# A change to a kernel

A Trainium2 kernel in raw Bass. Each change is traced through the code before it is run; then its result is given, and at the end why.

## The inputs

From the reference program:

~~~python
D_MODEL = 1024
BATCH = 1
SEQ = 512
DEPTH = 1
DEC_BATCH = 1
DEC_SEQ = 32
PAST_LEN = 128
CHUNK = 64
Q_BLOCK = 128
H_A = 8
DH_A = 64
WA = H_A * DH_A
H_B = 8
DK_B = 64
DV_B = 128
QK_B = H_B * DK_B
V_B = H_B * DV_B
CONV_W = 4
CONV_DIM = 2 * QK_B + V_B
N_GROUPS = 4
EXPERTS_PER_GROUP = 8
N_EXPERTS = N_GROUPS * EXPERTS_PER_GROUP
TOP_K = 2
D_EXPERT = 512
MOE_BLOCK = 128
EPS = 1e-6
IN_SPLITS = (WA, WA, WA, H_A, QK_B, QK_B, V_B, H_B, H_B, V_B, D_MODEL, D_MODEL)
D_IN = 3 * WA + H_A + 2 * QK_B + V_B + 2 * H_B + V_B + 2 * D_MODEL
kernel_name = "fox_gdn_hier_moe_streaming_step"
_drawn_inputs = setup_inputs
def setup_inputs(seed: int = 0) -> dict:
    key = jax.random.key(seed)
    ks = jax.random.split(key, 32)
    f32 = jnp.float32
    L = DEPTH
    def nrm(k, shape, scale):
        return jax.random.normal(k, shape, f32) * scale
    def gain(k, shape):
        return 1.0 + 0.05 * jax.random.normal(k, shape, f32)
    dt = jnp.exp(jax.random.uniform(ks[13], (L, H_B), f32, math.log(0.001), math.log(0.1)))
    return {
        "x_prompt": nrm(ks[0], (BATCH, SEQ, D_MODEL), 1.0),
        "x_sample": nrm(ks[1], (DEC_BATCH, DEC_SEQ, D_MODEL), 1.0),
        "cache_fox_k": nrm(ks[2], (L, DEC_BATCH, PAST_LEN, H_A, DH_A), 1.0),
        "cache_fox_v": nrm(ks[3], (L, DEC_BATCH, PAST_LEN, H_A, DH_A), 1.0),
        "cache_fox_logf": jax.nn.log_sigmoid(1.0 + jax.random.normal(ks[4], (L, DEC_BATCH, PAST_LEN, H_A), f32)),
        "state_gdn": nrm(ks[5], (L, DEC_BATCH, H_B, DK_B, DV_B), 0.1),
        "state_gdn_conv": nrm(ks[6], (L, DEC_BATCH, CONV_W - 1, CONV_DIM), 1.0),
        "g_mix": gain(ks[7], (L, D_MODEL)),
        "w_in": nrm(ks[8], (L, D_MODEL, D_IN), D_MODEL ** -0.5),
        "b_f": 1.0 + 0.1 * jax.random.normal(ks[9], (L, H_A), f32),
        "g_qnorm": gain(ks[10], (L, DH_A)),
        "g_knorm": gain(ks[11], (L, DH_A)),
        "w_conv": nrm(ks[12], (L, CONV_W, CONV_DIM), CONV_W ** -0.5),
        "a_log": jnp.log(jax.random.uniform(ks[14], (L, H_B), f32, 1.0, 16.0)),
        "dt_bias": dt + jnp.log(-jnp.expm1(-dt)),
        "g_onorm": gain(ks[15], (L, DV_B)),
        "b_gate": nrm(ks[16], (L, 2 * D_MODEL), 0.1),
        "w_br_a": nrm(ks[17], (L, WA, D_MODEL), WA ** -0.5),
        "w_br_b": nrm(ks[18], (L, V_B, D_MODEL), V_B ** -0.5),
        "w_out": nrm(ks[19], (L, D_MODEL, D_MODEL), D_MODEL ** -0.5),
        "g_ffn": gain(ks[20], (L, D_MODEL)),
        "w_grp": nrm(ks[21], (L, D_MODEL, N_GROUPS), D_MODEL ** -0.5),
        "b_grp": nrm(ks[22], (L, N_GROUPS), 0.01),
        "w_exp": nrm(ks[23], (L, D_MODEL, N_EXPERTS), D_MODEL ** -0.5),
        "b_exp": nrm(ks[24], (L, N_EXPERTS), 0.01),
        "w_e1": nrm(ks[25], (L, N_EXPERTS, D_MODEL, D_EXPERT), D_MODEL ** -0.5),
        "w_e3": nrm(ks[26], (L, N_EXPERTS, D_MODEL, D_EXPERT), D_MODEL ** -0.5),
        "w_e2": nrm(ks[27], (L, N_EXPERTS, D_EXPERT, D_MODEL), D_EXPERT ** -0.5),
    }
def setup_inputs(seed=0):
    import zlib
    import numpy as np
    out = dict(_drawn_inputs(seed))
    spreads = {}
    factors = {'b_grp': 2.777, 'b_exp': 4.275}
    for name, (base, spread) in spreads.items():
        noise = np.random.default_rng([zlib.crc32(name.encode()), seed]).standard_normal(out[name].shape)
        drawn = base * np.exp(spread * noise) if base else spread * noise
        out[name] = __import__('jax').numpy.asarray(drawn.astype(out[name].dtype))
    for name, factor in factors.items():
        out[name] = (out[name] * factor).astype(out[name].dtype)
    return out
~~~

## The kernel

This version passes the check below. Parts that the changes do not touch are left out, as marked.

~~~python
from contextlib import ExitStack
import concourse.bass as bass
from concourse import mybir
DT = mybir.dt
F32, F32R, I32, U32 = DT.float32, DT.float32r, DT.int32, DT.uint32
ALU = mybir.AluOpType
ACT = mybir.ActivationFunctionType
AX = mybir.AxisListType
D = 1024
KD = D // 128
NS, NP = 32, 512
NT = NS + NP
HALF = NT // 2
TILES = [(0, NS)] + [(NS + 128 * i, 128) for i in range(NP // 128)]
# ... lines 15 to 21 left out
NE, GROUPS, PER_GROUP, FE = 32, 4, 8, 512
# ... lines 23 to 26 left out
RING = 3
# ... lines 28 to 31 left out
NEG = -1e30
# ... lines 33 to 47 left out
class Marks:
    def __init__(self, sem, names):
        self.sem, self.at, self.made = sem, {n: i + 1 for i, n in enumerate(names)}, 0
    def mark(self, ins, name):
        self.made += 1
        assert self.at[name] == self.made, (name, self.at[name], self.made)
        return ins.then_inc(self.sem, 1)
    def wait(self, eng, name):
        eng.wait_ge(self.sem, self.at[name])
class Chain:
    def __init__(self, eng, sem, start=0):
        self.eng, self.sem, self.n = eng, sem, start
# ... lines 60 to 63 left out
class Kernel:
    def __init__(self, nc, ins, outs):
        self.nc, self.i, self.o = nc, ins, outs
        self.top = ExitStack()
        self.live, self.at, self.filled = [], {}, {}
    def sb(self, name, shape, dt=F32, ctx=None, high=False):
        size = 4
        for n in shape[1:]:
            size *= n
        size = -(-size // 32) * 32
        low, top = -(-self.nc.sbuf_base // 32) * 32, self.nc.sbuf_top // 32 * 32
        at = top - size if high else low
        for a, b in sorted(self.live, reverse=high):
            if (at >= b) if high else (at + size <= a):
                break
            at = min(at, a - size) if high else max(at, b)
        assert low <= at <= top - size, (name, size, sorted(self.live))
        span = (at, at + size)
        self.live.append(span)
        (ctx or self.top).callback(self.live.remove, span)
        self.at[name] = at
        return self.nc.alloc_sbuf_tensor_at(name, shape, dt, offset=at)
    def over(self, name, shape, dt, of, skip=0):
        return self.nc.alloc_sbuf_tensor_at(name, shape, dt, offset=self.at[of] + skip)
    def within(self, name, shape, dt, of, room):
# ... lines 89 to 93 left out
        assert self.filled[of] <= room, (name, self.filled[of])
        return self.over(name, shape, dt, of, skip)
    def sem(self, name, ctx=None):
        s = self.nc.alloc_semaphore(name=name)
        if ctx is None:
            self.stage_sems.append(s)
        return s
    def run(self, part):
        self.stage_sems = []
        with ExitStack() as self.stage:
            part(self)
        self.nc.clear_and_free_semaphores(self.stage_sems)
        self.nc.all_engine_barrier()
    def marks(self, name, names):
        return Marks(self.sem(name), list(names))
    def chain(self, eng, which):
        c = self.chains.get(which)
        if c is None:
            c = self.chains[which] = Chain(eng, self.sem("own_" + which, self.top))
        c.eng = eng
        return c
def build(nc, ins, outs):
    k = Kernel(nc, ins, outs)
    k.chains = {}
    with k.top:
        for which in ("vector", "scalar"):
            k.chain(None, which)
# ... lines 121 to 126 stand in the diff
        scratch = lambda name, *shape: nc.dram_tensor("g_" + name, list(shape), F32).ap()
        k.p_inverse, k.p_flipped = scratch("p_inverse", 128, 1024), scratch("p_flipped", 128, 1024)
        k.s_blocks, k.s_inverse = scratch("s_blocks", H, 1024), scratch("s_inverse", H, 1024)
        k.mt_rows, k.at_rows = scratch("mt_rows", 128, 4 * H, 128), scratch("at_rows", 128, 4 * H, 128)
        k.vz = scratch("values_gates", 12, 128, NT)
        tail = k.top.enter_context(ExitStack())
        rows = k.top.enter_context(ExitStack())
        with ExitStack() as mixer:
# ... lines 135 to 138 left out
            conv_ctx = mixer.enter_context(ExitStack())
            k.conv_ctx = conv_ctx
            k.fox_ctx, k.triu_ctx = mixer.enter_context(ExitStack()), mixer.enter_context(ExitStack())
            with ExitStack() as k.stream_ctx:
# ... lines 143 to 156 left out
                k.first_stream = Stream(k, "cv", chunks, k.stream_ctx, emptier, k.top,
                                        lambda c, h: k.bank[h if c > NCC else 2 * (c % 2) + h],
                                        lambda c: c - 1 if c > NCC else c - 2)
                with ExitStack() as k.start_ctx:
                    k.run(start)
                    k.run(convolved_projections)
                k.run(delta_net)
                conv_ctx.close()
                k.ybh = k.sb("yb_hi", [128, H, NT], F32R, k.yb_ctx)
                k.ybl = k.over("yb_lo", [128, H, NT], F32R, "conv_v")
                k.rows["yb"] = (k.ybh, k.ybl)
                attention(k)
                k.yb_ctx.close()
                k.sb("late", [128, 2 * KD * NT + 2 * KD * 512], F32, tail)
                k.mp = k.over("mix_prompt", [128, 4, 2, KD, 128], F32R, "late", 0)
# ... lines 172 to 178 stand in the diff
def start(k):
    nc, i = k.nc, k.i
    k.head_ones = k.sb("head_ones", [128, 128], F32, k.mixer)
    k.triu = k.sb("triu", [128, 512], F32, k.triu_ctx)
# ... lines 183 to 203 left out
    filled, ints, done, early = (k.sem("const_" + n) for n in ("filled", "ints", "done", "early"))
    k.small_in, k.hist_in = k.sem("small_in", k.top), k.sem("hist_in", k.top)
    x_loaded = [k.sem(f"x_loaded{t}") for t in range(5)]
    gain, zeroed = k.sem("nt_gain"), k.sem("nt_zeroed")
    rms = k.sem("nt_rms")
    normed = k.sem("nt_normed")
    moved = k.sem("nt_moved")
    hi_done = k.sem("nt_hi")
    lo_done = k.sem("nt_lo")
    with nc.Block() as block:
        @block.vector
        def _(v):
# ... lines 216 to 218 left out
            nc.vector.memset(k.striu[:], 1.0).then_inc(early, 1)
# ... lines 220 to 231 left out
            def normalise(t):
                c0, n = TILES[t]
                v.wait_ge(rms, t + 1)
                c(nc.vector.reciprocal(rr[0:n, t:t + 1], rt[0:n, t:t + 1]))
                if t >= 2:
                    v.wait_ge(moved, t - 1)
                nc.vector.scalar_tensor_tensor(out=xn[0:n, t % 2, :], in0=x[0:n, t, :], scalar=rr[0:n, t:t + 1],
                                               in1=g_mix[0:n, :], op0=ALU.mult, op1=ALU.mult).then_inc(normed, 1)
            v.wait_ge(gain, 16)
# ... lines 241 to 252 left out
        def _(g):
            g.wait_ge(early, 1)
# ... lines 255 to 258 left out
            g.memset(k.first_stream.raw[:, 0], 0.0).then_inc(zeroed, 1)
# ... lines 260 to 262 left out
            g.affine_select(out=k.later_neg[:], in_=k.later_neg[:], compare_op=ALU.is_ge, fill=NEG, base=0,
                            pattern=[[1, 128]], channel_multiplier=-1).then_inc(done, 1)
            g.affine_select(out=k.causal_neg[:], in_=k.causal_neg[:], compare_op=ALU.is_ge, fill=NEG, base=0,
# ... lines 266 to 278 left out
        def _(sp):
            for t, (c0, n) in enumerate(TILES):
                src = i["x_sample"][0] if t == 0 else i["x_prompt"][0, 128 * (t - 1):128 * t, :]
                sp.dma_start(x[0:n, t, :], src).then_inc(x_loaded[t], 16)
                if t == 0:
                    sp.dma_start(g_mix[:], i["g_mix"].broadcast_to([128, D])).then_inc(gain, 16)
            sp.wait_ge(zeroed, 1)
# ... lines 286 to 289 left out
            with nc.allow_non_contiguous_dma(reason="small parameters"):
# ... lines 291 to 303 left out
                for dst, src in loads:
                    sp.dma_start(dst, src).then_inc(k.small_in, 16)
                k.small_loads = 16 * len(loads)
        @block.scalar
        def _(a):
            c = k.chain(a, "scalar")
            a.wait_ge(early, 1)
            def squares(t):
# ... lines 312 to 314 left out
                nc.scalar.activation(rt[0:n, t:t + 1], stat[0:n, 0, t:t + 1], ACT.Sqrt, bias=k.eps[0:n, :],
                                     scale=1.0 / D).then_inc(rms, 1)
            def high(t):
                c0, n = TILES[t]
                a.wait_ge(moved, t + 1)
# ... lines 320 to 334 left out
        def _(pe):
            pe.wait_ge(ints, 1)
            for t, (c0, n) in enumerate(TILES):
# ... lines 338 to 343 left out
                last.then_inc(moved, 1)
# ... lines 345 to 357 left out
class Stream:
# ... lines 359 to 374 left out
        before = sum(1 for j in range(c) if self.emptier[j] == self.emptier[c])
        eng.wait_ge(self.emptied_of(c), 2 * before + h + 1)
    def load(self, sp, c):
# ... lines 378 to 380 left out
        for dst0, src in srcs:
            w = src.shape[-1]
            sp.dma_start(self.raw[:, c % RAWS, 0:nk, dst0:dst0 + w], src).then_inc(self.loaded[c % RAWS], 16)
    def loads_of(self, c):
        return 16 * sum(len(self.chunks[j][0]) for j in range(c % RAWS, c + 1, RAWS))
    def ahead(self, a, c, h):
# ... lines 387 to 403 left out
    def part(self, pe, c, h, d):
# ... lines 405 to 410 left out
        cols = slice(h * HALF, (h + 1) * HALF)
# ... lines 412 to 427 left out
        self.parts, at = {}, 0
# ... lines 429 to 439 left out
def convolved_projections(k):
# ... lines 441 to 445 left out
    with ExitStack() as ctx:
# ... lines 447 to 455 left out
        logged, rows, turned, copied = (k.sem("sm_" + n) for n in ("logged", "rows", "turned", "copied"))
# ... lines 457 to 468 left out
        with nc.Block() as block:
            @block.sync
            def _(sp):
# ... lines 472 to 479 left out
                sp.wait_ge(copied, 1)
# ... lines 481 to 492 left out
            def _(pe):
                for d in range(KD):
                    s.part(pe, 0, 1, d)
                for c in range(NCC):
                    s.product(pe, c + 1)
                    if c == 4:
# ... lines 499 to 502 left out
                        last.then_inc(turned, 1)
                    if c in group_at:
                        pe.wait_ge(copied, 1)
# ... lines 506 to 539 left out
            def _(v):
# ... lines 541 to 553 left out
                for c in range(NCC):
# ... lines 555 to 559 left out
                    if c == 5:
                        v.wait_ge(turned, 1)
                        c_(nc.vector.tensor_copy(k.smt[:, 1:5, :], k.bank[4][:, 0:384].rearrange("p (t m) -> p t m", t=4)))
                        nc.vector.tensor_copy(k.smt[0:NS, 0, :], k.bank[5][0:NS, 0:96]).then_inc(copied, 1)
# ... lines 564 to 581 left out
class Norms:
    def __init__(self, k, name, items, sq, rt, pairs):
        self.k, self.items, self.sq, self.rt, self.pairs = k, items, sq, rt, pairs
        self.nsq, self.nrt, self.npairs = sq.shape[1], rt.shape[1], len(pairs)
        self.squared, self.summed, self.logged, self.rooted, self.scaled = (
            k.sem(f"{name}_{n}") for n in ("squared", "summed", "logged", "rooted", "scaled"))
    def square(self, g, j):
# ... lines 589 to 592 left out
        self.k.nc.gpsimd.tensor_tensor(self.sq[:, j % self.nsq, :], T[:, c, :], T[:, c, :], ALU.mult).then_inc(self.squared, 1)
    def sums(self, pe, group):
        for j in group:
            pe.wait_ge(self.squared, j + 1)
# ... lines 597 to 634 left out
def delta_net(k):
# ... lines 636 to 652 left out
    with ExitStack() as ctx:
        sb = lambda name, shape, dt=F32: k.sb("g_" + name, shape, dt, ctx)
# ... lines 655 to 680 left out
        sem = lambda name: k.sem("g_" + name)
# ... lines 682 to 686 left out
        zeroed, unit, blocks_in, solved, flipped, back = (sem(n) for n in ("zeroed", "unit", "blocks_in", "solved", "flipped", "back"))
# ... lines 688 to 707 left out
        V, Ub, O, J = B[0:2], B[2], B[3:5], B[5]
        before, after = lambda t: S[:, (t + 1) % 2], lambda t: S[:, t % 2]
        cols = lambda t: slice(TILES[t][0], TILES[t][0] + TILES[t][1])
# ... lines 711 to 716 left out
        with nc.Block() as block:
            @block.sync
            def _(sp):
# ... lines 720 to 746 left out
                for r in range(1, 5):
                    for w, made, rows_out, gone in ((0, mt_m, k.mt_rows, mt_out), (1, at_m, k.at_rows, at_out)):
                        for a in A:
                            made.wait(sp, (r, a))
# ... lines 751 to 766 left out
                sp.wait_ge(zeroed, 2)
# ... lines 768 to 1028 left out
            def _(v):
# ... lines 1030 to 1053 left out
                for r in R:
                    w = width(r)
                    for a in A:
# ... lines 1057 to 1059 left out
                        for u in P4:
                            h, t, o = heads(r, a)[u], tiles(r)[u], slice(u * w, u * w + w)
                            dst = mts[:, h, :] if r == 0 else made_ring[:, 0, r % 2, a, u, :]
# ... lines 1063 to 1065 left out
                    for a in A:
# ... lines 1067 to 1069 left out
                        dst = ats[:, a::2, :] if r == 0 else made_ring[:, 1, r % 2, a]
# ... lines 1071 to 1086 left out
                def next_state(t):
# ... lines 1088 to 1090 left out
                    dst = after(t).rearrange("p u n -> p (u n)")
# ... lines 1092 to 1132 left out
            def _(s):
                act = nc.scalar.activation
                def keep(name):
                    for c, h in fill.halves(name):
# ... lines 1137 to 1140 left out
                        dst = k.fT[:, c - c0_, f] if i < 0 else stage[:, i % 2, f]
                        act(dst, s_.bank(c, h)[:, 0:HALF], ACT.Copy if i < 4 else ACT.Silu).then_inc(s_.emptied_of(c), 1)
# ... lines 1143 to 1237 left out
            def _(g):
# ... lines 1239 to 1250 left out
                gp.memset(Xs[:], 0.0).then_inc(zeroed, 1)
                gp.memset(Xt[:], 0.0).then_inc(zeroed, 1)
# ... lines 1253 to 1333 left out
def head_rows(k):
    nc, ctx = k.nc, k.stage
    s_, fT, vt, kTs = k.first_stream, k.fT, k.vt, k.kTs
    sb = lambda name, shape: k.sb("f1_" + name, shape, F32, ctx)
# ... lines 1338 to 1351 left out
    SK = PAST + NS
    with nc.Block() as block:
        @block.sync
        def _(sp):
# ... lines 1356 to 1361 left out
            for t, (c0, n) in enumerate(TILES):
                for what, src, sem, gone in (("k", kt[0:n, t % 2, :], kc, k_out[t % 2]), ("v", vt[0:n, t, :], vc, v_out)):
                    sp.wait_ge(sem, t + 1)
                    dst = k.o[what + ("_s" if t == 0 else "_p")][0, 0].rearrange("t h c -> t (h c)")
                    dst = dst if t == 0 else dst[128 * (t - 1):128 * t, :]
                    sp.dma_start(dst, src).then_inc(gone, 16)
# ... lines 1368 to 1380 left out
        def _(pe):
# ... lines 1382 to 1384 left out
            def turn(t, bank, src, turned, copied):
                c0, n = TILES[t]
                if t >= 2:
                    pe.wait_ge(copied, t - 1)
                for c in range(4):
                    last = nc.tensor.transpose(bank[t % 2][0:n, 128 * c:128 * c + 128], src[:, c, c0:c0 + n], k.ident[:])
                last.then_inc(turned, 1)
# ... lines 1392 to 1506 left out
def fox_heads(k):
# ... lines 1508 to 1512 left out
    SK = PAST + NS
# ... lines 1514 to 1520 left out
    sb = lambda name, shape, dt=F32: k.sb("f_" + name, shape, dt, ctx)
# ... lines 1522 to 1524 left out
    masked, bias, biasc, score, biased, probs, scaled, turned, turnedc, out, outh, outl = (
        k.sem("f_" + n) for n in ("masked", "bias", "biasc", "score", "biased", "probs", "scaled", "turned", "turnedc",
# ... lines 1527 to 1530 left out
    with nc.Block() as block:
        @block.gpsimd
        def _(g):
            def mask(j):
# ... lines 1535 to 1537 left out
                if 0 < t < 4:
                    g.wait_ge(biased, j)
# ... lines 1540 to 1556 left out
        def _(pe):
# ... lines 1558 to 1568 left out
            def scores(j):
# ... lines 1570 to 1572 left out
                if j >= 1:
                    pe.wait_ge(biased, j)
# ... lines 1575 to 1579 left out
            def turn(j):
# ... lines 1581 to 1588 left out
                last.then_inc(turned, 1)
# ... lines 1590 to 1616 left out
        def _(v):
# ... lines 1618 to 1628 left out
            def biases(j):
# ... lines 1630 to 1633 left out
                if j >= 2:
                    v.wait_ge(turned, j - 1)
                cols = slice(0, nk) if t == 0 else slice(SK, SK + nk)
                for a in A:
                    last = nc.vector.tensor_tensor_reduce(out=pr[0:n, j % 2, a, 0:nk], in0=S[a][0:n, 0:nk],
                                                          in1=ncb[0:n, p % 2, a, cols], scale=1.0, scalar=-3e38,
                                                          op0=ALU.add, op1=ALU.max, accum_out=st[0:n, 0, 2 * j + a:2 * j + a + 1])
                own(last)
                nc.vector.tensor_scalar(st[0:n, 1, 2 * j:2 * j + 2], st[0:n, 0, 2 * j:2 * j + 2], -1.0, None, ALU.mult)\
                    .then_inc(biased, 1)
# ... lines 1644 to 1668 left out
        def _(a):
            def keep(name):
                for c, h in fill.halves(name):
# ... lines 1672 to 1676 left out
                    s_.ahead(a, c, h)
            def spread(p, i):
                x, f = sides[i]
                a.wait_ge(bias, 4 * p + i + 1)
                if p >= 2 and i == 0:
                    a.wait_ge(biased, 5 * (p - 1))
                nc.scalar.activation(ncb[:, p % 2, x, f], Z[:, 0:f.stop - f.start], ACT.Copy).then_inc(biasc, 1)
            def exps(j):
                p, t = items[j]
                n, nk, blocks = sizes(t)
                a.wait_ge(biased, j + 1)
# ... lines 1688 to 1692 left out
            def copy(j):
                p, t = items[j]
                n, nk, blocks = sizes(t)
                a.wait_ge(turned, j + 1)
# ... lines 1697 to 1723 left out
def mixed_rows(k):
# ... lines 1725 to 1730 left out
    with nc.Block() as block:
        @block.sync
        def _(sp):
            for j in range(4):
# ... lines 1735 to 1744 stand in the diff
                        s_.split_lo(g, GA0 + 2 * c + x + LEAD)
                o.split_lo(g, c)
                if c >= 2:
                    o.split_lo(g, KD + c - 2)
# ... lines 1749 to 1758 left out
        def _(a):
            for c in range(KD):
# ... lines 1761 to 1763 left out
                for h in range(2):
                    keep_gate(k, a, g, h, ga[:, c % 2, :], c)
                    s_.ahead(a, g, h)
                o.split_hi(a, c)
                for h in range(2):
                    a.wait_ge(s_.half, 2 * (g + 1) + h + 1)
                    s_.ahead(a, g + 1, h)
# ... lines 1771 to 1795 left out
class OutStream:
    def __init__(self, k, ctx):
        self.k = k
        self.raw = k.over("o_raw", [128, KD, 512], F32, "late", 2 * 4 * KD * NT)
        self.wlo = k.over("o_lo", [128, KD, 512], F32R, "late", 2 * 4 * KD * NT)
        self.whi = k.over("o_hi", [128, KD, 512], F32R, "late", 2 * 4 * KD * NT + 4 * KD * 512)
# ... lines 1802 to 1807 left out
    def load(self, sp, j):
        if j >= KD:
            sp.wait_ge(self.used, j - KD + 1)
        src = self.k.i["w_out"][0, 128 * (j % KD):128 * (j % KD) + 128, 512 * (j // KD):512 * (j // KD) + 512]
        sp.dma_start(self.raw[:, j % KD, :], src).then_inc(self.loaded[j % KD], 16)
# ... lines 1813 to 1833 left out
        for d in chunks:
            if first:
                pe.wait_ge(self.lo, self.turn[KD + d] + 1)
            last = self.products(pe, bank, t, d, d == 0)
        return last
# ... lines 1839 to 1844 stand in the diff
    k.w1, k.w3, k.w2 = [], [], []
    k.w1_loaded, k.w3_loaded, k.w2_loaded = ([sem(f"{w}_loaded{s}") for s in range(n)]
                                             for w, n in (("w1", RING + 1), ("w3", RING + 1), ("w2", RING)))
    for s in range(2):
        k.w1.append(k.sb(f"e_w1_{s}", [128, KD, FE], F32, k.rings))
        k.w3.append(k.sb(f"e_w3_{s}", [128, KD, FE], F32, k.rings))
        k.w2.append(k.sb(f"e_w2_{s}", [128, FE // 128, D], F32, k.rings))
    s, size = 2, 4 * KD * FE
    k.w1.append(k.over(f"e_w1_{s}", [128, KD, FE], F32, "late", 0))
    k.w3.append(k.over(f"e_w3_{s}", [128, KD, FE], F32, "late", size))
    k.w2.append(k.over(f"e_w2_{s}", [128, FE // 128, D], F32, "late", 2 * size))
    k.w1.append(k.over("e_w1_3", [128, KD, FE], F32, "late", 3 * size))
# ... lines 1857 to 1863 stand in the diff
    k.nmore = k.sb("more_blocks", [1, 1], I32, ctx)
    k.wt = k.sb("token_weight", [128, 5, 2], F32, ctx)
    keep = lambda name, *dims: k.sb("c_" + name, [128] + list(dims), F32, ctx)
    k.lg, k.gm, k.em8, k.rank = keep("logits", 5, NL), keep("gmax", 5, 8), keep("emax", 5, 8), keep("rank", 2, 5)
    k.oh, k.iota, k.token, k.total = keep("oh", 2, 5, NE), keep("iota", NE), keep("token", 5), keep("total", NE)
    k.slots, k.half = keep("slots", 2 * SLOTS), keep("half", 2)
    k.last_tabled, k.cleared = sem("last_tabled"), sem("b_cleared")
    k.gain = k.sb("g_ffn_runs", [128, KD], F32, ctx)
    k.xn, k.xg = keep("xn", D), k.sb("b_rows", [128, RING, D // 2], F32, ctx)
    k.first_oh = k.over("c_first_oh", [128, 5, SLOTS], F32, "b_rows")
    k.sb("b_work", [128, D], F32, ctx)
    k.xT = k.over("b_xT", [128, KD, SLOTS], F32, "b_work")
    k.hm = k.over("b_hidden", [128, FE // 2], F32, "b_work", 4 * KD * SLOTS)
    k.hT = k.over("b_hiddenT", [128, 2, 128], F32, "b_work", 4 * KD * SLOTS + 2 * FE)
    k.xn_s = [k.over("c_xn_sample0", [128, D // 2], F32, "late", 16 * KD * FE),
# ... lines 1879 to 1893 stand in the diff
    return src[0, e] if isinstance(e, int) else src[0, bass.ds(e, 1)].rearrange("o r n -> (o r) n")
def load_weights(k, sp, name, tiles, loaded, e, slot):
    src = expert_matrix(k, name, e).rearrange("(p k) n -> p (k n)", p=128)
    sp.dma_start(tiles[slot][:].rearrange("p k n -> p (k n)"), src).then_inc(loaded[slot], 16)
def load_up(k, sp, e, slot):
    load_weights(k, sp, "w_e1", k.w1, k.w1_loaded, e, slot)
    load_weights(k, sp, "w_e3", k.w3, k.w3_loaded, e, slot)
def load_half(k, sp, name, tile, part, e, loaded):
    src = expert_matrix(k, name, e).rearrange("(p k) n -> p (k n)", p=128)
    half = slice(2048 * part, 2048 * part + 2048)
    sp.dma_start(tile[:].rearrange("p k n -> p (k n)")[:, half], src[:, half]).then_inc(loaded, 16)
def load_down_half(k, sp, e, slot, part, loaded):
    src = expert_matrix(k, "w_e2", e).rearrange("(a p b) n -> p a (b n)", a=2, p=128)
    sp.dma_start(k.w2[slot][:].rearrange("p (a b) n -> p a (b n)", a=2)[:, part], src[:, part]).then_inc(loaded, 16)
def load_down(k, sp, e, slot):
    src = expert_matrix(k, "w_e2", e).rearrange("(a p b) n -> p a (b n)", a=2, p=128)
    sp.dma_start(k.w2[slot][:].rearrange("p (a b) n -> p a (b n)", a=2), src).then_inc(k.w2_loaded[slot], 16)
def project_and_choose(k):
    nc, o = k.nc, k.out_stream
    V, T = nc.vector, k.early
    xn, xn_s, junk, xT = [k.xn, T("xn_odd", D)], k.xn_s, k.xn_s[1], [T(f"xT{m}", 4, 128) for m in range(3)]
    s0, s1, rt, rr = T("sum0", 5), T("sum1", 5), T("root", 5), T("rms", 5)
    iN, sN, token_i = T("iota_i", NE, dt=I32), T("slot_i", 2 * SLOTS, dt=I32), T("token_i", 5, dt=I32)
# ... lines 1917 to 1925 stand in the diff
    k.tabled = tabled = [k.sem(f"c_tabled{j}") for j in range(2)]
    placed = k.sem("c_placed")
    P, TA, TB, L, C, S = k.bank[0:2], k.bank[2], k.bank[3], k.bank[4:6], k.bank[6], k.bank[7]
    slot = lambda i: i % 2 if i < 4 else 2
    tiles = [(i, t, TILES[t][0], TILES[t][1]) for i, t in enumerate(ORDER)]
# ... lines 1931 to 1940 stand in the diff
        sp.wait_ge(projected, 2)
        load_weights(k, sp, "w_e1", k.w1, k.w1_loaded, 2, 2)
        sp.wait_ge(projected, 4)
        load_weights(k, sp, "w_e3", k.w3, k.w3_loaded, 2, 2)
        sp.wait_ge(projected, 5)
        load_down(k, sp, 2, 2)
        load_weights(k, sp, "w_e1", k.w1, k.w1_loaded, 3, 3)
        sp.wait_ge(k.normed, 5)
        sp.wait_ge(k.picked, 1)
# ... lines 1950 to 1957 stand in the diff
        g.iota(token_i[:], pattern=[[256, 5]], base=-256 - 2 * NT, channel_multiplier=2).then_inc(made, 1)
        g.wait_ge(made, 3)
        g.iota(token_i[:, 0:1], pattern=[[0, 1]], base=2 * NP - 2 * NT, channel_multiplier=2).then_inc(made, 1)
        for j in (2 * KD - 2, 2 * KD - 1):
# ... lines 1962 to 1967 left out
    def on_scalar(a):
        def move(i, n, h, bank):
            m = 2 * i + h
            a.wait_ge(turned, m + 1)
            if m >= 3:
                a.wait_ge(scored, m - 2)
            nc.scalar.activation(xT[m % 3][:, :, 0:n], bank[:, 0:4 * n].rearrange("p (k n) -> p k n", k=4), ACT.Copy)\
                .then_inc(moved, 1)
# ... lines 1976 to 1978 left out
        a.wait_ge(zeroed, 1)
        for i, t, c0, n in tiles:
            a.wait_ge(added0, i + 1)
            nc.scalar.activation(junk[0:n, :], k.x[0:n, t, 0:512], ACT.Square, accum_out=s0[0:n, t:t + 1]).then_inc(squared, 1)
            a.wait_ge(squared, i + 1)
        move(0, tiles[0][3], 0, TA)
        for s in range(1, RING):
            nc.scalar.activation(k.xg[:, s, :], k.striu[:, 0:1].broadcast_to([128, D // 2]), ACT.Copy).then_inc(k.cleared, 1)
        a.wait_ge(based, 1)
        for i, t, c0, n in tiles:
            if i >= 1:
                move(i, n, 0, TA)
            a.wait_ge(added1, i + 1)
            c(nc.scalar.activation(junk[0:n, :], k.x[0:n, t, 512:], ACT.Square, accum_out=s1[0:n, t:t + 1]))
            nc.scalar.activation(rt[0:n, t:t + 1], s1[0:n, t:t + 1], ACT.Sqrt, bias=s0[0:n, t:t + 1],
                                 scale=1.0 / D).then_inc(rms, 1)
# ... lines 1995 to 2010 left out
    def on_tensor(pe):
        def turn(i, t, n, h, bank):
            if h == 0:
                pe.wait_ge(added0, 5 if i == 0 else i + 1)
            else:
                pe.wait_ge(added1, i + 1)
            if i >= 1:
                pe.wait_ge(moved, 2 * i + h - 1)
# ... lines 2019 to 2021 left out
            last.then_inc(turned, 1)
        def score(i, n, h):
            pe.wait_ge(moved, 2 * i + h + 1)
            if h == 0:
                pe.wait_ge(weighed, 1)
                if i >= 2:
                    pe.wait_ge(biased, i - 1)
            for d in range(4):
                last = nc.tensor.matmul(L[i % 2][0:n, 0:NL], xT[(2 * i + h) % 3][:, d, 0:n], k.wr[:, 4 * h + d, :],
                                        start=(h == 0 and d == 0), stop=(h == 1 and d == 3))
            last.then_inc(scored, 1)
        def count(i, n):
            pe.wait_ge(chosen, i + 1)
            if i >= 1:
                pe.wait_ge(ranked, i)
                nc.tensor.matmul(C[0:n, 0:NE], k.ones[:, 0:n], run[:, i % 2, :], start=True, stop=False)
            nc.tensor.matmul(C[0:n, 0:NE], k.striu[0:n, 0:n], both[0:n, slot(i), :], start=(i == 0), stop=True).then_inc(counted, 1)
        def place(i, n):
            pe.wait_ge(ranked, i + 1)
            for j in range(2):
                at = 2 * NE * (i == 4) + NE * j
                last = nc.tensor.matmul(S[:, at:at + NE], r1[j][0:n, :], b1[0:n, j, :],
# ... lines 2044 to 2053 left out
        def project(i, chunks):
            if i >= 2:
                pe.wait_ge(added1, i - 1)
# ... lines 2057 to 2077 left out
        pe.wait_ge(chosen, 6)
        nc.tensor.matmul(L[1][:, 0:NE], k.ones[:], run[:, 1, :], start=True, stop=True).then_inc(counted, 1)
# ... lines 2080 to 2082 left out
    def on_vector(v):
        c = k.chain(v, "vector")
        V.memset(s0[:], 0.0).then_inc(zeroed, 1)
# ... lines 2086 to 2094 left out
        c(V.memset(run[:], 0.0))
        v.wait_ge(o.x_loaded, 32)
        for i, t, c0, n in tiles:
            V.tensor_tensor(k.x[0:n, t, 0:512], k.x[0:n, t, 0:512], k.bank[2 + t][0:n, :], ALU.add).then_inc(added0, 1)
        v.wait_ge(made, 4)
        V.tensor_copy(k.iota[:], iN[:])
# ... lines 2101 to 2107 stand in the diff
            t, n = tiles[i][1], tiles[i][3]
            if i >= 1:
                v.wait_ge(listed, i)
            for j in range(2):
                V.tensor_scalar(b1[0:n, j, :], k.oh[0:n, j, t, :], k.token[0:n, t:t + 1], None, ALU.mult)
# ... lines 2113 to 2125 left out
        for i, t, c0, n in tiles:
            rows = slice(0, n)
            v.wait_ge(projected, i + 1)
            V.tensor_tensor(k.x[rows, t, 512:], k.x[rows, t, 512:], P[i % 2][rows, :], ALU.add).then_inc(added1, 1)
            if i >= 1:
                ranks(i - 1)
            v.wait_ge(rms, i + 1)
            V.reciprocal(rr[rows, t:t + 1], rt[rows, t:t + 1]).then_inc(inverted, 1)
            v.wait_ge(inverted, i + 1)
            v.wait_ge(scored, 2 * i + 2)
            V.scalar_tensor_tensor(out=k.lg[rows, t, :], in0=L[i % 2][rows, 0:NL], scalar=rr[rows, t:t + 1],
                                   in1=k.br[rows, :], op0=ALU.mult, op1=ALU.add).then_inc(biased, 1)
            v.wait_ge(biased, i + 1)
# ... lines 2139 to 2141 left out
            c(V.tensor_scalar(pen[rows, :], k.iota[rows, 0:GROUPS], gf[rows, :], NEG, ALU.not_equal, ALU.mult))
            c(V.tensor_tensor(em[rows, :].rearrange("p (g e) -> p g e", g=GROUPS),
                              k.lg[rows, t, 8:].rearrange("p (g e) -> p g e", g=GROUPS),
                              pen[rows, :].unsqueeze(2).broadcast_to([n, GROUPS, PER_GROUP]), ALU.add))
# ... lines 2146 to 2151 left out
            V.tensor_tensor(both[rows, slot(i), :], k.oh[rows, 0, t, :], k.oh[rows, 1, t, :], ALU.add).then_inc(chosen, 1)
            v.wait_ge(chosen, i + 1)
            op = V.tensor_tensor(run[:, (i + 1) % 2, :], run[:, i % 2, :], both[:, slot(i), :], ALU.add)
            if i < 4:
                c(op)
            else:
                op.then_inc(chosen, 1)
# ... lines 2159 to 2169 left out
        V.scalar_tensor_tensor(out=k.idx[:, 0:NE], in0=sums[:, 0:NE], scalar=k.half[:, 0:1], in1=sums[:, NE:2 * NE],
                               op0=ALU.add, op1=ALU.add).then_inc(k.picked, 1)
    return on_sync, on_gpsimd, on_scalar, on_tensor, on_vector
def expert_blocks(k):
    nc = k.nc
    V = nc.vector
    FH, NF = FE // 2, FE // 128
    further = -(-NT // SLOTS)
    ctx = k.stage
    at = k.sb("b_index", [128, RING], I32, ctx)
    to = k.sb("b_target", [128, 1], I32, ctx)
# ... lines 2181 to 2183 left out
    y = k.over("b_y", [128, D // 2], F32, "late", 16 * KD * FE)
    T = lambda name, *dims: k.sb("m_" + name, [128] + list(dims), F32, ctx)
    which, second, target = T("sums", 2 * NE), T("second", NE), T("target", NE)
    gd, e2, gs, wa = T("gdiff", 5, GROUPS), T("e2", 5), T("gsum", 5), T("wa", 5)
    full, ov, oi, ob = T("full", further - 1), T("over", NE), T("cum", 2, NE), T("before", NE)
    obr, q, s_ = T("obr", 10), T("q", 10), T("s", 10)
    cmpq = k.over("m_cmpq", [128, 10, further - 1], F32, "c_xn")
    past = 4 * 5 * 2 * SLOTS
    cmpt = k.over("m_cmpt", [128, NE, further - 1], F32, "c_xn", past)
    tmp = k.over("m_tmp", [128, 10, NE], F32, "c_xn", past)
    blk, more, tv = T("blk", 10), T("more", 10), T("tokens", 2, 5)
    r1 = k.over("m_rank_oh", [128, 5, 2 * SLOTS], F32, "c_xn")
    last_oh = k.over("m_last_oh", [128, 5, 2 * SLOTS], F32, "c_xn")
    last_rows = k.over("m_last_rows", [128, 5, 128], F32, "e_w1_1")
    weigh = k.over("m_weigh", [128, 5, 128], F32, "c_xn")
    nothing = k.over("b_nothing", [128, D // 2], F32, "c_xn", 2 * D)
    ohw = T("last_weight", 2, 5)
    other = k.over("m_other", [128, 2 * SLOTS], F32, "c_xn", past)
    b1 = k.over("m_blk_oh", [128, 10, MORE], F32, "c_xn", past)
    cmpj, ejf = k.over("m_cmpj", [128, MORE, NE], F32, "c_xn"), T("ejf", MORE)
    names = ("index", "first", "up", "silu", "hidden", "hturned", "hcopied", "down", "out")
    turned, copied = k.turned, k.copied
# ... lines 2206 to 2208 left out
    blank, blanked, weighed, last_made, last_turned, last_kept, last_in, finished = (k.sem("m_" + n) for n in (
        "blank", "blanked", "weighed", "last_made", "last_turned", "last_kept", "last_in", "finished"))
# ... lines 2211 to 2218 left out
    def fetch(g, b, half, n, prev):
        wait(g, turned, prev + 1)
        nc.gpsimd.tensor_copy(at[:, half:half + 1], k.idx[:, bass.ds(b, 1)]).then_inc(index, 1)
        g.wait_ge(index, b + 1 - RING)
        nc.gpsimd.tensor_tensor(spare[:, 0:1], k.one[0:SLOTS, :], k.one[0:SLOTS, :], ALU.add)
        g.indirect_dma_start(out=xg[:, half, :], out_offset=None, in_=k.halves,
                             in_offset=bass.IndirectOffsetOnAxis(ap=at[:, half:half + 1], axis=0),
                             bounds_check=2 * NT - 1, oob_is_err=False).then_inc(gathered[half], 16)
        g.wait_ge(gathered[half], 16 * n + 16)
    def scatter(g, b, column):
        g.wait_ge(out, b + 1)
        nc.gpsimd.tensor_copy(to[:], k.dst[:, bass.ds(column, 1)]).then_inc(aimed, 1)
# ... lines 2231 to 2234 left out
    def turn(pe, b, half, n):
        pe.wait_ge(gathered[half], 16 * n + 16)
        pe.wait_ge(copied, 2 * b)
# ... lines 2238 to 2252 left out
    def products(pe, b, u, nu, d2, nd, half, m, own=False, ahead=None, halves=False):
        if own:
            turn(pe, b, half, m).then_inc(turned, 1)
        pe.wait_ge(copied, 2 * b + 1)
        wait(pe, hidden, b)
        for bank, w, loaded, made in ((1, k.w1, k.w1_loaded, first), (2, k.w3, k.w3_loaded, up)):
# ... lines 2259 to 2261 left out
            for d in range(KD):
                if bank == 1 and d == 4:
                    pe.wait_ge(copied, 2 * b + 2)
# ... lines 2265 to 2271 left out
            last.then_inc(made, 1)
        if ahead is not None:
            turn(pe, b + 1, *ahead).then_inc(turned, 1)
# ... lines 2275 to 2295 left out
    def columns(v, b, a):
        if a == 0:
            v.wait_ge(turned, b + 1)
            wait(v, up, b)
        f = slice(4 * a, 4 * a + 4)
        nc.vector.tensor_tensor(xT[:, f], X[a][:, 0:4 * SLOTS].rearrange("p (k s) -> p k s", k=4),
                                k.gain[:, f].unsqueeze(2).broadcast_to([128, 4, SLOTS]), ALU.mult).then_inc(copied, 1)
# ... lines 2303 to 2358 left out
    def on_sync(sp):
# ... lines 2360 to 2396 left out
        for m, t in enumerate(ORDER):
            c0, rows = TILES[t]
            sp.wait_ge(finished, 2 * m + 2)
            dst = k.o["y_s"][0] if t == 0 else k.o["y_p"][0, 128 * (t - 1):128 * t, :]
            sp.dma_start(dst, k.x[0:rows, t, :]).then_inc(summed, 16)
# ... lines 2402 to 2438 left out
    def on_tensor(pe):
# ... lines 2440 to 2455 left out
        turn_first().then_inc(turned, 1)
# ... lines 2457 to 2459 left out
        pe.wait_ge(weighed, 1)
# ... lines 2461 to 2479 left out
    def on_scalar(a):
# ... lines 2481 to 2484 left out
        def beside(b):
            if b == NE - 2:
# ... lines 2487 to 2492 left out
                last.then_inc(weighed, 1)
        run_blocks(a, scalar_part, beside)
    def on_vector(v):
# ... lines 2496 to 2579 left out
        aim(which, NE, k.dst[:, 0:NE]).then_inc(targets, 1)
# ... lines 2581 to 2656 left out
~~~

## The check

Each version is built for the chip and then run in the instruction-level simulator with its race detector on. The run must end, and the outputs must be finite and agree with the reference within bounds. A version can fail by a data race, a semaphore race, a deadlock, NaN or inf, wrong values, a read of memory that it has not written, or a refusal by the build. The simulator fills memory that was never written with NaN and refuses most reads of bytes that still belong to an earlier tile.

## Change 1, to the kernel above

~~~diff
--- before.py
+++ after.py
@@ -121,6 +121,7 @@
         k.gathered = [k.sem(f"b_gathered{s}", k.top) for s in range(RING)]
         k.got = [k.sem(f"y_got{m}", k.top) for m in range(10)]
         k.late = k.sem("late_stores", k.top)
+        k.router_padded, k.router_loaded = k.sem("router_padded", k.top), k.sem("router_loaded", k.top)
         k.bank = [k.top.enter_context(nc.psum_tensor(f"bank{b}", [128, 512], F32)) for b in range(8)]
         k.table = nc.dram_tensor("token_rows", [NT, D], F32).ap()
         k.ytok = nc.dram_tensor("choice_rows", [4 * NT, D // 2], F32).ap()
@@ -172,7 +173,9 @@
                 k.ms = k.over("mix_sample", [128, 2, KD, NS], F32R, "late", 4 * 2 * KD * NP)
                 k.out_stream = OutStream(k, tail)
                 k.x = k.sb("x_rows", [128, 5, D], F32, rows)
-                k.run(mixed_rows)
+                with ExitStack() as router:
+                    k.router_rows = k.sb("router_rows", [128, ROUTER], F32, router)
+                    k.run(mixed_rows)
         with ExitStack() as k.experts, ExitStack() as k.rings:
             expert_tensors(k)
             k.run(choices_and_experts)
@@ -1735,10 +1738,15 @@
                 o.load(sp, j)
             sp.dma_start(k.x[0:NS, 0, :], k.i["x_sample"][0]).then_inc(o.x_loaded, 16)
             sp.dma_start(k.x[:, 1:5, :], k.i["x_prompt"][0].rearrange("(t p) n -> p t n", p=128)).then_inc(o.x_loaded, 16)
+            sp.wait_ge(k.router_padded, 2)
+            load_router(k, sp)
             for j in range(4, 2 * KD - 2):
                 o.load(sp, j)
         @block.gpsimd
         def _(g):
+            wr, br, cols, runs = router_parts(k)
+            g.memset(wr, 0.0).then_inc(k.router_padded, 1)
+            g.memset(br, NEG).then_inc(k.router_padded, 1)
             for c in range(KD):
                 for x in range(2):
                     if GA0 + 2 * c + x + LEAD < len(s_.chunks):
@@ -1839,6 +1847,7 @@
 ORDER = [1, 2, 3, 4, 0]
 ROW0 = [NP] + [128 * t for t in range(4)]
 NL = 8 + NE
+ROUTER = KD * NL + NL + 2 * KD
 def expert_tensors(k):
     nc, ctx = k.nc, k.experts
     sem = lambda name: k.sem(name, ctx)
@@ -1857,7 +1866,7 @@
     k.w3.append(k.sb("e_w3_3", [128, KD, FE], F32, k.rings, high=True))
     k.halves = k.table.rearrange("t (two n) -> (t two) n", two=2)
     k.rest, k.begun, k.front = [sem(f"rest{i}") for i in range(3)], sem("b_begun"), [sem(f"front{i}") for i in range(2)]
-    k.router_loaded, k.turned, k.copied = (sem(n) for n in ("router_loaded", "b_turned", "b_copied"))
+    k.turned, k.copied = sem("b_turned"), sem("b_copied")
     k.idx = k.sb("slot_token", [128, NB], I32, ctx)
     k.dst = k.sb("slot_target", [128, NB], I32, ctx)
     k.eid = k.sb("more_expert", [1, MORE], I32, ctx)
@@ -1879,15 +1888,22 @@
               k.over("c_xn_sample1", [128, D // 2], F32, "b_work", 4 * KD * SLOTS)]
     k.joined = sem("b_joined")
     k.early = lambda name, *dims, dt=F32: k.within("c_" + name, [128] + list(dims), dt, "e_w3_3", size)
-    k.wr, k.br, k.gcol = k.early("w_router", KD, NL), k.early("b_router", NL), k.early("g_ffn_cols", KD)
+    k.wr, k.br = k.early("w_router", KD, NL), k.early("b_router", NL)
+    ahead = k.at["router_rows"] - k.at["e_w2_0"]
+    assert 0 <= ahead <= 4 * (KD * FE - ROUTER)
+def router_parts(k):
+    at = (0, KD * NL, KD * NL + NL, KD * NL + NL + KD, ROUTER)
+    wr, br, cols, runs = (k.router_rows[:, a:b] for a, b in zip(at[:-1], at[1:]))
+    return wr.rearrange("p (k n) -> p k n", k=KD), br, cols, runs
 def load_router(k, sp):
+    wr, br, cols, runs = router_parts(k)
     with k.nc.allow_non_contiguous_dma(reason="router columns"):
-        for dst, src in ((k.wr[:, :, 0:GROUPS], k.i["w_grp"][0].rearrange("(k p) n -> p k n", p=128)),
-                         (k.wr[:, :, 8:], k.i["w_exp"][0].rearrange("(k p) n -> p k n", p=128)),
-                         (k.gcol[:], k.i["g_ffn"][0].rearrange("(k p) -> p k", p=128)),
-                         (k.br[:, 0:GROUPS], k.i["b_grp"].broadcast_to([128, GROUPS])),
-                         (k.br[:, 8:], k.i["b_exp"].broadcast_to([128, NE])),
-                         (k.gain[:], k.i["g_ffn"][0].rearrange("(p k) -> p k", k=KD))):
+        for dst, src in ((wr[:, :, 0:GROUPS], k.i["w_grp"][0].rearrange("(k p) n -> p k n", p=128)),
+                         (wr[:, :, 8:], k.i["w_exp"][0].rearrange("(k p) n -> p k n", p=128)),
+                         (cols, k.i["g_ffn"][0].rearrange("(k p) -> p k", p=128)),
+                         (br[:, 0:GROUPS], k.i["b_grp"].broadcast_to([128, GROUPS])),
+                         (br[:, 8:], k.i["b_exp"].broadcast_to([128, NE])),
+                         (runs, k.i["g_ffn"][0].rearrange("(p k) -> p k", k=KD))):
             sp.dma_start(dst, src).then_inc(k.router_loaded, 16)
 def expert_matrix(k, name, e):
     src = k.i[name]
@@ -1917,9 +1933,9 @@
     gi, gf, pen, em, ei, ef = T("gidx", 8, dt=U32), T("gsel", 1), T("penalty", GROUPS), T("em", NE), T("eidx", 8, dt=U32), T("esel", 2)
     both, run, tmp = T("both", 3, NE), T("run", 2, NE), T("tmp", NE)
     r1, b1 = [T(f"rank_oh{j}", 2 * SLOTS) for j in range(2)], T("blk_oh", 2, NE)
-    made, padded, zeroed, based, weighed, added0, added1, squared, rms, turned, moved, scored, biased, chosen, \
+    made, zeroed, based, weighed, added0, added1, squared, rms, turned, moved, scored, biased, chosen, \
         counted, ranked, listed, projected, columns, inverted, k.picked, k.normed = (k.sem("c_" + n) for n in (
-            "made", "padded", "zeroed", "based", "weighed", "added0", "added1", "squared", "rms", "turned", "moved",
+            "made", "zeroed", "based", "weighed", "added0", "added1", "squared", "rms", "turned", "moved",
             "scored", "biased", "chosen", "counted", "ranked", "listed", "projected", "columns", "inverted", "picked", "normed"))
     sums = both[:, 0:2, :].rearrange("p a e -> p (a e)")
     other, scaled = T("first_other", SLOTS), T("first_scaled", 1)
@@ -1931,10 +1947,8 @@
     def on_sync(sp):
         for j in (2 * KD - 2, 2 * KD - 1):
             o.load(sp, j)
-        load_weights(k, sp, "w_e1", k.w1, k.w1_loaded, 0, 0)
-        sp.wait_ge(padded, 2)
-        load_router(k, sp)
-        load_weights(k, sp, "w_e3", k.w3, k.w3_loaded, 0, 0)
+        load_up(k, sp, 0, 0)
+        sp.wait_ge(weighed, 1)
         load_down(k, sp, 0, 0)
         load_up(k, sp, 1, 1)
         load_down(k, sp, 1, 1)
@@ -1950,8 +1964,6 @@
         sp.wait_ge(tabled[1], 32)
         load_weights(k, sp, "w_e3", k.w3, k.w3_loaded, 3, 3)
     def on_gpsimd(g):
-        g.memset(k.wr[:], 0.0).then_inc(padded, 1)
-        g.memset(k.br[:], NEG).then_inc(padded, 1)
         g.iota(iN[:], pattern=[[1, NE]], base=0, channel_multiplier=0).then_inc(made, 1)
         g.iota(sN[:].rearrange("p (a g r) -> p a g r", a=2, r=SPREAD), pattern=[[0, 2], [1, SLOTS // SPREAD], [SLOTS // SPREAD, SPREAD]],
                base=0, channel_multiplier=0).then_inc(made, 1)
@@ -2101,7 +2113,10 @@
         V.tensor_copy(k.slots[:], sN[:])
         c(V.tensor_copy(k.token[:], token_i[:]))
         v.wait_ge(k.router_loaded, 16 * 6)
-        V.tensor_tensor(k.wr[:], k.wr[:], k.gcol[:].unsqueeze(2).broadcast_to([128, KD, NL]), ALU.mult).then_inc(weighed, 1)
+        wr, br, cols, runs = router_parts(k)
+        V.tensor_copy(k.br[:], br)
+        c(V.tensor_copy(k.gain[:], runs))
+        V.tensor_tensor(k.wr[:], wr, cols.unsqueeze(2).broadcast_to([128, KD, NL]), ALU.mult).then_inc(weighed, 1)
         v.wait_ge(squared, 5)
         V.tensor_scalar(s0[:], s0[:], 1.0 / D, EPS, ALU.mult, ALU.add).then_inc(based, 1)
         def ranks(i):
~~~

### Trace

1. The diff, hunk by hunk.
- `build`: semaphores `router_padded` and `router_loaded`, both under `k.top`.
- Mixer: new SBUF tensor `router_rows` [128, ROUTER], alive around `k.run(mixed_rows)`.
- `mixed_rows`: sync waits `router_padded` >= 2, then runs `load_router`. GpSimd does two memsets first.
- `ROUTER = KD*NL + NL + 2*KD`, module level.
- `expert_tensors`: `router_loaded` removed from this context.
- `k.gcol` is dropped, an assertion is added on `e_w2_0`, and `router_parts` and a retargeted `load_router` are added.
- `project_and_choose`: semaphore `padded` removed.
- `on_sync`: `load_up(0,0)`, a wait on `weighed`, then `load_down(0,0)`.
- `on_gpsimd`: two memsets removed.
- `on_vector`: copies into `k.br` and `k.gain`; the `k.wr` product reads the new rows.

2. Semaphores. `k.sem(name, ctx)` appends to `stage_sems` only `if ctx is None`. Both new semaphores pass `k.top`, so the call before any `run` does not touch the missing list, and `clear_and_free_semaphores(self.stage_sems)` after `mixed_rows` does not clear `router_loaded`. In the last stage there is one more in `k.top` (`router_padded`), one fewer in experts plus one more in top (`router_loaded`), and one fewer `c_padded`: net 0. Earlier stages hold two more; their total cannot be formed. The `made, zeroed, ...` tuple and its name list both lose one item at position two, so the pairing holds.

3. Layout. NL = 40, KD = 8. ROUTER = 320 + 40 + 16 = 376 floats, 1504 bytes, already a multiple of 32. `router_parts` has at = (0, 320, 360, 368, 376): `wr` 320 floats rearranged to [8, 40], `br` 40, `cols` 8, `runs` 8. The four slices tile the tensor with no overlap. DMA shapes: `wr[:, :, 0:4]`, `wr[:, :, 8:]` (32), `cols` [128, 8], `br[:, 0:4]`, `br[:, 8:]` (32), `runs` [128, 8]. These equal the shapes of the old targets. `ROUTER` and `NL` are defined below `build`, but are read only when it is called.

4. Padding against DMA. Columns 4:8 of `wr` and `br` are written only by the memsets. GpSimd: `g.memset(wr, 0.0).then_inc(k.router_padded, 1)` and `g.memset(br, NEG)...`, value 2 at the end. Sync: `sp.wait_ge(k.router_padded, 2)` before six DMAs. Value 2 is reached only with both memsets complete. `cols` and `runs` need no padding, since their DMAs cover all of them. GpSimd writing SBUF is legal. No write-write race here.

5. Can the new wait in `mixed_rows` hang? The memsets stand first in the GpSimd block, before any shown wait. Sync reaches the wait after o.load(0..3) and the two x loads. Then `for j in range(4, 2 * KD - 2)` continues as before. Nothing the memsets need comes from sync, so no cycle closes.

6. Loaded count. Six DMAs at 16 give 96; the only printed wait is `v.wait_ge(k.router_loaded, 16 * 6)`. The DMA page warns that an intermediate value of a shared semaphore says nothing; 96 is the full sum, so all six have landed. The increments may arrive before or after the stage barrier, and as the semaphore is not cleared both cases serve.

7. Do the bytes survive after the `router` stack closes? `live.remove` frees the span while DMAs may still be in flight and the vector read is one stage later. Who writes these bytes next? `expert_tensors` assigns them again, and its assertion demands 0 <= at(router_rows) - at(e_w2_0) <= 4*(4096 - 376) = 14880. `e_w2_0` is [128, 4, 1024], 16384 bytes; 14880 + 1504 = 16384. So when the assertion holds, all rows lie within `e_w2_0`, which is live under `k.rings`, and no other `sb` tensor of the last stage can take them. The low-address search depends on spans live in the mixer, created on omitted lines; whether the assertion holds cannot be computed. A miss would stop the build.

8. Writers of `e_w2_0`. `load_down(k, sp, 0, 0)` is the first printed one. It follows `sp.wait_ge(weighed, 1)`. `weighed` is raised by the product reading `wr` and `cols`. The readers of `br` and `runs` are earlier vector instructions: `V.tensor_copy(k.br[:], br)` carries no increment, and `c(V.tensor_copy(k.gain[:], runs))` follows. Could the unmarked copy be overtaken? The VectorE queue is strict FIFO and, as the Trainium skill's PSUM page says of engine-attached updates, the increment fires on instruction completion; the `br` copy is ahead of two later ones, one of them in the chain. The existing pair `k.slots`, `k.token` has the same shape and hands `slots` on. The `Chain` call itself is on omitted lines. The printed overlays of the last stage use `late`, `b_rows`, `b_work`, `c_xn`, `e_w1_1` and `e_w3_3`, none `e_w2_0`.

9. `load_up(k, sp, 0, 0)` now issues before `weighed`. It writes `e_w1_0` and `e_w3_0`, disjoint from `e_w2_0` as separate live spans. The removed `padded` wait guarded only the memsets of the old `k.wr` and `k.br`; `w_e3` slot 0 merely stood behind it. Those memsets are gone too.

10. Does sync waiting on `weighed` close a cycle? The vector path to `weighed` on the printed lines: `o.x_loaded` 32 (loads from the previous stage), five adds from banks 2..6, `made` 4, `router_loaded` 96. Sync before the wait gives `o.load` 14 and 15 and `load_up`. `made` = iota 1, 2, 3, wait 3, then 4; the removed memsets were not in this count. None of these needs `load_down(0,0)` or expert 1. The later sync waits on `projected` follow the output projection, whose loads 14 and 15 precede the new wait. Lines before `x_loaded` on vector are partly omitted, unchanged. No cycle.

11. New destinations. `k.wr` and `k.br` lie in `e_w3_3` through `k.early`; dropping `gcol` lowers `filled`. Both are now written whole, padding included: 0 * gain = 0 in columns 4:8 of every chunk, and `br` holds NEG there. PE reads `k.wr` after `pe.wait_ge(weighed, 1)`; vector reads `k.br` much later. `e_w3_3` is loaded after `tabled[1]` >= 32, long after. `k.gain` is read in `columns` by vector, after the chained copy; the DMA formerly wrote it with the same `(p k)` source as `runs`. The product has two SBUF inputs both starting at partition 0, so the quadrant hazard does not arise; all dtypes are F32.

12. Name capture. `on_vector` gains locals `wr, br, cols, runs`; printed code there uses `k.wr`, `k.br` and `run`, so none is shadowed. In the `mixed_rows` GpSimd block, the loop names `c`, `x` are separate.

13. First use of `router_rows` in `mixed_rows`: earlier owners of those bytes finished compute before `k.run`'s `all_engine_barrier`. Might an output DMA counted by `late_stores` still read a freed span? Its issue and wait lines are left out, so this stays open, as does space in `mixed_rows`, where growth is 1504 bytes.

14. Weighing. Every printed edge closes. The riskiest new access is the vector read of `router_rows` inside `e_w2_0`, closed by `sp.wait_ge(weighed, 1)` ahead of `load_down` and by the assertion. What remains is placement on omitted lines: the assertion, room, and an old store in flight. The forecast is a pass.

Verdict before the run: it passes the check (chance of passing: 84 in 100).

### Result

The version passed the check.

## Why change 1 passed

A near version read memory that it had not written, or went out of bounds:

~~~text
RuntimeError: Attempt to read data for sbuf tensor c_router_rows_8438 (id: 147) accessed memory that's potentially conflicting with
  - router_rows_7228 (line 85, 
~~~

From that version to this one:

~~~diff
--- before.py
+++ after.py
@@ -1892,5 +1892,4 @@
     ahead = k.at["router_rows"] - k.at["e_w2_0"]
     assert 0 <= ahead <= 4 * (KD * FE - ROUTER)
-    k.router_rows = k.over("c_router_rows", [128, ROUTER], F32, "e_w2_0", ahead)
 def router_parts(k):
     at = (0, KD * NL, KD * NL + NL, KD * NL + NL + KD, ROUTER)
~~~

The easiest place to break was the crossing between stages. The DMAs in `mixed_rows` write `k.router_rows`, allocated as "router_rows", and VectorE reads those bytes one stage later, after the `router` stack has dropped the span. In this version `k.router_rows` is never rebound. `wr, br, cols, runs = router_parts(k)` therefore gives VectorE views of the same tensor that the memsets and `load_router` wrote.

The near version also had `k.router_rows = k.over("c_router_rows", [128, ROUTER], F32, "e_w2_0", ahead)`. Its address was identical, but the first VectorE reads went through a tensor under which nothing had been written. The message names that pair: a read for `c_router_rows_8438` conflicting with `router_rows_7228`. The rule comes from the message and the stated check: in most reads, bytes still belonging to an earlier tensor may not be read through another.

The bytes stay intact because `assert 0 <= ahead <= 4 * (KD * FE - ROUTER)` bounds the offset by 14880. The 1504 bytes then end by 16384, the size of `e_w2_0`. `sp.wait_ge(weighed, 1)` keeps `load_down(k, sp, 0, 0)` behind the last reader.

On a chip. No chip run of this version is shown, and a pass in the simulator leaves that open.

The trace in hindsight. The forecast was right. Steps 7 and 8 decided it: the rows lie inside `e_w2_0`, and its first printed load waits on `weighed`. Neither step tested which tensor handle is read, the risk that the near version shows. Recounted values hold: 376 floats, 1504 bytes, 14880, 16384, 96, loads 14 and 15. The result settles for the simulator the placement assertion and the room left open in steps 7 and 13, and the old store doubted in step 13. It also settles the cycle doubt of step 10, which rested partly on omitted lines. Step 8 relied on the omitted body of `Chain`.

To carry over. When data loaded in one stage is read in a later one over reassigned SBUF, check that the read uses the same tensor object as the write, since most reads of bytes that still belong to the earlier tensor, at an equal address under a new name, are refused by this simulator. Check too that the first load into the new owner waits for the last reader.
